# A change to a kernel

A Trainium2 kernel in raw Bass. Each change is traced through the code before it is run; then its result is given, and at the end why.

## The inputs

From the reference program:

~~~python
D_MODEL = 1024
BATCH = 1
SEQ = 512
DEPTH = 1
DEC_BATCH = 1
DEC_SEQ = 1024
PAST_LEN = 128
D_RWKV = 512
RWKV_HEAD = 64
RWKV_HEADS = D_RWKV // RWKV_HEAD
W_LORA = 32
A_LORA = 32
G_LORA = 96
GN_EPS = 64e-5
C_CONV = 512
CONV_W = 31
LN_EPS = 1e-5
N_BRANCHES = 2
N_EXPERTS = 16
D_FF_EXPERT = 1024
CAPACITY_FACTOR = 2
RMS_EPS = 1e-6
RWKV_COLS = 3 * D_RWKV + 2 * W_LORA + 2 * A_LORA + G_LORA
IN_COLS = RWKV_COLS + 2 * C_CONV + N_BRANCHES * D_MODEL
kernel_name = "hybrid_rwkv7_conformer_ec_moe_encoder"
_drawn_inputs = setup_inputs
def setup_inputs(seed: int = 0) -> dict:
    key = jax.random.key(seed)
    ks = jax.random.split(key, 32)
    L, D, E, F = DEPTH, D_MODEL, N_EXPERTS, D_FF_EXPERT
    f32 = jnp.float32
    nrm = lambda k, shape, s: jax.random.normal(k, shape, f32) * s
    return {
        "x_prompt": nrm(ks[0], (BATCH, SEQ, D), 1.0),
        "x_sample": nrm(ks[1], (DEC_BATCH, DEC_SEQ, D), 1.0),
        "norm_mix": 1.0 + nrm(ks[2], (L, D), 0.05),
        "w_in": nrm(ks[3], (L, D, IN_COLS), D ** -0.5),
        "shift_mu_prev": jax.random.uniform(ks[4], (L, RWKV_COLS), f32, 0.0, 0.5),
        "shift_mu_next": jax.random.uniform(ks[5], (L, RWKV_COLS), f32, 0.0, 0.5),
        "decay_w0": jax.random.uniform(ks[6], (L, 2, D_RWKV), f32, -5.0, -1.0),
        "decay_up": nrm(ks[7], (L, 2, W_LORA, D_RWKV), 0.1),
        "iclr_a0": nrm(ks[8], (L, 2, D_RWKV), 0.1),
        "iclr_up": nrm(ks[9], (L, 2, A_LORA, D_RWKV), 0.1),
        "gate_up": nrm(ks[10], (L, G_LORA, D_RWKV), G_LORA ** -0.5),
        "k_k": 0.85 + nrm(ks[11], (L, D_RWKV), 0.05),
        "k_a": 1.0 + nrm(ks[12], (L, D_RWKV), 0.05),
        "r_k": nrm(ks[13], (L, RWKV_HEADS, RWKV_HEAD), 0.1),
        "lnx_w": 1.0 + nrm(ks[14], (L, D_RWKV), 0.05),
        "lnx_b": nrm(ks[15], (L, D_RWKV), 0.02),
        "w_o_rwkv": nrm(ks[16], (L, D_RWKV, D), D_RWKV ** -0.5),
        "dw_kernel": nrm(ks[17], (L, CONV_W, C_CONV), CONV_W ** -0.5),
        "dw_bias": nrm(ks[18], (L, C_CONV), 0.02),
        "conv_ln_w": 1.0 + nrm(ks[19], (L, C_CONV), 0.05),
        "conv_ln_b": nrm(ks[20], (L, C_CONV), 0.02),
        "w_o_conv": nrm(ks[21], (L, C_CONV, D), C_CONV ** -0.5),
        "w_out": nrm(ks[22], (L, D, D), D ** -0.5),
        "norm_ffn": 1.0 + nrm(ks[23], (L, D), 0.05),
        "router_w": nrm(ks[24], (L, D, E), D ** -0.5),
        "router_b": nrm(ks[25], (L, E), 0.01),
        "exp_w_gate": nrm(ks[26], (L, E, D, F), D ** -0.5),
        "exp_w_up": nrm(ks[27], (L, E, D, F), D ** -0.5),
        "exp_w_down": nrm(ks[28], (L, E, F, D), F ** -0.5),
        "norm_final": 1.0 + nrm(ks[29], (D,), 0.05),
    }
def setup_inputs(seed=0):
    import zlib
    import numpy as np
    out = dict(_drawn_inputs(seed))
    spreads = {}
    factors = {'decay_up': 4.592,
     'iclr_a0': 3.725,
     'k_k': 3.644,
     'k_a': 2.898,
     'lnx_w': 3.434,
     'lnx_b': 7.835,
     'dw_bias': 4.051,
     'conv_ln_b': 5.72,
     'router_b': 25.484,
     'conv_ln_w': 3.485,
     'norm_ffn': 2.703}
    for name, (base, spread) in spreads.items():
        noise = np.random.default_rng([zlib.crc32(name.encode()), seed]).standard_normal(out[name].shape)
        drawn = base * np.exp(spread * noise) if base else spread * noise
        out[name] = __import__('jax').numpy.asarray(drawn.astype(out[name].dtype))
    for name, factor in factors.items():
        out[name] = (out[name] * factor).astype(out[name].dtype)
    return out
~~~

## The kernel

This version passes the check below. Parts that the changes do not touch are left out, as marked.

~~~python
import numpy as np
import concourse.bass as bass
from concourse import mybir
from contextlib import ExitStack
F32 = mybir.dt.float32
U32 = mybir.dt.uint32
F32R = mybir.dt.float32r
ALU = mybir.AluOpType
ACT = mybir.ActivationFunctionType
AXIS = mybir.AxisListType
P = 128
D = 1024
KD = D // P
# ... lines 14 to 16 left out
NB = T // BLK
DR = 512
HEADS, HD = 8, 64
HP = DR // P
# ... lines 21 to 24 left out
CT = CC // P
TAPS = 31
PAD = TAPS // 2
E = 16
FF = 1024
CAP = [2 * T_PROMPT // E, 2 * T_SAMPLE // E]
CH = 64
NCH = T // CH
# ... lines 33 to 54 left out
for _name, _n in (("mask_a", 4 * HD), ("mask_b", 4 * HD), ("mask_y", 2 * HD), ("level", 2 * HD),
                  ("own", 4), ("ident_pair", HD), ("eye", 16 * 16), ("keep", 2 * NCH)):
# ... lines 57 to 59 left out
def constants():
# ... lines 61 to 70 left out
    for d in range(2):
        after = t[:, None] > t[None, :] if d == 0 else t[:, None] < t[None, :]
# ... lines 73 to 75 left out
        keep = np.ones((P, NCH))
        keep[:, T_PROMPT // CH - 1 if d == 0 else T_PROMPT // CH] = 0
        put("keep", keep, d * NCH)
    for n, b in enumerate((16, 32)):
        row, col = t[:, None] // b, t[None, :] // b
        put("level", np.tile((row % 2 == 0) & (col == row + 1), (2, 1)), n * HD)
# ... lines 82 to 115 left out
    g.banks = ctx.enter_context(nc.psum_tensor("bank", [P, 8 * BLK], F32))
    g.bank = [g.banks[:, i * BLK:(i + 1) * BLK] for i in range(8)]
# ... lines 118 to 173 left out
def taps_at(s):
    for i, at in enumerate(GROUP_AT):
        n = s - at - 5
        if 0 <= n:
            first = [0, 3, 7, 11, 15, 19, 23, 27, 31] if i < CT - 1 else [0, 3, 7, 11, 15, 20, 26, 31]
            if n + 1 < len(first):
                return [(i, tap) for tap in range(first[n], first[n + 1])]
# ... lines 181 to 244 left out
def scan_front(nc, a, g):
# ... lines 246 to 254 left out
    bank = g.bank
# ... lines 256 to 291 left out
    def products(pe, d, j, first, second):
# ... lines 293 to 295 left out
        for hp in L4:
            for r in ROWS:
                if d == 0:
                    nc.tensor.matmul(bank[first][r, hp * P:(hp + 1) * P], KB[d][u][r, hp, 1, c],
                                     AR[d][u][r, hp, :, c], start=True, stop=True)
                else:
                    nc.tensor.matmul(bank[first][r, hp * P:hp * P + CH], KB[d][u][r, hp, 1, c],
# ... lines 303 to 371 left out
def project(nc, a, g, block, e):
    with ExitStack() as ctx:
# ... lines 374 to 427 left out
        bank = lambda t, b: g.bank[3 * (t % 2) + b]
# ... lines 429 to 549 left out
        def _(pe):
# ... lines 551 to 559 left out
            def first(t, b, k):
# ... lines 561 to 566 left out
            def part(t, b, ks):
                for k in ks:
                    if t == 0 and k % 2 == 0:
                        pe.wait_ge(h_split, 4 * b + k // 2 + 1)
                    mm = first(t, b, k)
# ... lines 572 to 1061 left out
MIX_TILES = 2 * KD
QT = BLK // P
def scan(nc, a, g, block, e):
    with ExitStack() as ctx:
# ... lines 1066 to 1109 left out
        bank = g.bank
# ... lines 1111 to 1524 left out
        def _(dve):
            tt = nc.vector.tensor_tensor
            ident = mk("ident_pair").unsqueeze(1).to_broadcast([P, HP, HD])
            def started():
                for d in DIRS:
                    for par, r in enumerate(ROWS):
                        keep = mk("keep", d * NCH, NCH)[r, :].unsqueeze(2).to_broadcast([HD, NCH, HP])
                        tt(decay[:, d, :, :, par], g.ends[r, d, :, :].rearrange("p h c -> p c h"), keep, ALU.mult)\
# ... lines 1533 to 1687 left out
def mixing(nc, a, g):
    SLOTS = MIX_TILES * NB
    SEG = 2 * E
    with ExitStack() as ctx:
# ... lines 1692 to 1720 left out
        top, top_p = sb("x_top", [48, CAP[1]]), sb("x_top_p", [48, CAP[0]])
        place, place_p = sb("x_place", [48, CAP[1]], U32), sb("x_place_p", [48, CAP[0]], U32)
        first, first_p = sb("x_first", [48, CAP[1]]), sb("x_first_p", [48, 2 * CAP[0]])
# ... lines 1724 to 1749 left out
        far_row = sem("x_far_row")
# ... lines 1751 to 1763 left out
        score_bank = g.bank[7]
# ... lines 1765 to 1774 left out
        squares_at = lambda j: (range(j - KD - 3, j - KD - 2) if KD + 3 <= j < MIX_TILES - 1 else
                                range(4, KD - 1) if j == MIX_TILES - 1 else ())
        with nc.Block() as block:
            @block.sync
            def _(sp):
                def load_w(s):
                    if s >= 2:
                        sp.wait_ge(w_split, s - 1)
                    sp.dma_start(w[s % 2], a["w_mix"][s % MIX_TILES, :, :]).then_inc(w_in[s % 2], 16)
# ... lines 1784 to 1826 left out
                for s in range(SLOTS):
                    n, j = divmod(s, MIX_TILES)
# ... lines 1829 to 1858 left out
            def _(pool):
# ... lines 1860 to 1882 left out
                def fetch_far():
                    pool.wait_ge(far_row, 1)
# ... lines 1885 to 1887 left out
                    pool.indirect_dma_start(g.tokens[1][:], None, g.h2_far, bass.IndirectOffsetOnAxis(ap=g.row[1][:], axis=0))\
                      .then_inc(g.fetched, 16)
                def fetch_near():
# ... lines 1891 to 1893 left out
                    pool.indirect_dma_start(g.tokens[0][:, 0:D // 2], None, g.h2.rearrange("t (x c) -> (t x) c", x=2),
                                            bass.IndirectOffsetOnAxis(ap=g.row[0][:], axis=0)).then_inc(g.fetched, 16)
# ... lines 1896 to 1902 left out
                pool.dma_start(norm[:], a["norms"][0:1, :].to_broadcast([P, D])).then_inc(c_in, 16)
                for i in range(CT):
                    conv_low(0, i)
                low(0)
                low(1)
                for s in range(SLOTS):
                    n, j = divmod(s, MIX_TILES)
                    if s + 1 < SLOTS and by_pool(s + 1):
                        if not by_pool(s):
                            pool.wait_ge(w_split, s + 1)
                        low(s + 1)
                    if n + 1 < NB:
                        if 3 <= j < 3 + QT:
                            both(n + 1, j - 3)
                        if 5 <= j < 5 + QT:
                            shift_extra(n + 1, j - 5)
                        if KD + 1 <= j < KD + 1 + QT:
                            weigh(n + 1, j - KD - 1)
                    else:
                        for o in squares_at(j):
                            if o >= 1:
                                fold_square(o)
                pool.wait_ge(c_in, 48)
                fetch_far()
                for q in range(QT):
                    x_norm(NB - 1, q)
                fetch_near()
            @block.tensor
            def _(pe):
                def gate_up(n, q):
                    pe.wait_ge(sg_in, 16 * (n + 1))
                    if n == 0 and q == 0:
                        pe.wait_ge(gup_in, 16)
                    if q >= 2:
                        pe.wait_ge(done, QT * n + q - 1)
                    elif n >= 2:
                        pe.wait_ge(*((x_copied, QT * (n - 1)) if q == 0 else (filled, n - 1)))
                    elif n == 1:
                        pe.wait_ge(done, QT * n - 1 + q)
                    nc.tensor.matmul(gate_bank(q)[:], sg[:, cols(q)], gup[:], start=True, stop=True).then_inc(gate, 1)
                def turn(n, q):
                    t = QT * n + q
                    pe.wait_ge(done, t + 1)
                    if q == 0 and n >= 2:
                        pe.wait_ge(x_copied, QT * (n - 1))
                    if t >= 1:
                        pe.wait_ge(y_split, t)
                    for hp in range(HP):
                        mm = nc.tensor.transpose(turn_bank[:, cols(hp)], ya[q][:, cols(hp)], g.c("ident"))
                    mm.then_inc(turned, 1)
                def mean(n):
                    pe.wait_ge(cv_in, 16 * n)
                    if n >= 2:
                        pe.wait_ge(lg_copied, n - 1)
                    for i in range(CT):
                        mm = nc.tensor.matmul(small_bank[:], g.c("ones"), cv[:, i, :], start=(i == 0),
                                              stop=(i == CT - 1))
                    mm.then_inc(c_mean, 1)
                def var(n):
                    pe.wait_ge(c_centred, CT * n)
                    for i in range(CT):
                        pe.wait_ge(c_squared, later(n, i) + 1)
                        mm = nc.tensor.matmul(small_bank[:], g.c("ones"), sq[i][:], start=(i == 0), stop=(i == CT - 1))
                    mm.then_inc(c_var, 1)
                def logits(n, half):
                    pe.wait_ge(x_done, KD * n + 4 * half + 4)
                    if half == 0:
                        pe.wait_ge(c_rooted, min(n + 1, NB - 1))
                        if n == NB - 1:
                            pe.wait_ge(lg_copied, NB - 1)
                    for group in range(4):
                        k = 4 * half + group
                        mm = nc.tensor.matmul(small_bank[2 * E * group:2 * E * group + 2 * E, :], rw_wide[:, k, :], xt[:, k, :],
                                              start=(half == 0), stop=(half == 1))
                    if half == 1:
                        mm.then_inc(scored, 1)
                def turn_logits(n):
                    pe.wait_ge(lg_copied, n + 1)
                    if n + 1 < NB:
                        pe.wait_ge(done, QT * (n + 2))
                    else:
                        pe.wait_ge(filled, n)
                        pe.wait_ge(kept, 1)
                    for q in range(QT):
                        mm = nc.tensor.matmul(score_bank[:, q * E:(q + 1) * E], lgt[:, cols(q)], add_groups[:],
                                              start=True, stop=True)
                    mm.then_inc(lg_turned, 1)
                def turn_x(n, q):
                    pe.wait_ge(x_done, KD * (n + 1))
                    out = x_bank
                    if n == NB - 1:
                        out = end_bank(q)
                        pe.wait_ge(x_copied, QT * n + max(q - 1, 0))
                    elif q >= 1:
                        pe.wait_ge(x_copied, QT * n + q)
                    else:
                        pe.wait_ge(done, QT * (n + 2))
                        pe.wait_ge(y_split, QT * (n + 2))
                    for k in range(KD):
                        mm = nc.tensor.transpose(out[:, cols(k)], xt[:, k, cols(q)], g.c("ident"))
                    mm.then_inc(x_turned, 1)
                def sum_squares(last):
                    if last:
                        pe.wait_ge(x_tile_squared, KD)
                    else:
                        pe.wait_ge(x_folded, KD - 2)
                        pe.wait_ge(x_copied, QT * (NB - 1))
                    v = square_at(KD - 1) if last else sq[3]
                    for q in range(QT):
                        out = last_bank if last else sum_bank
                        mm = nc.tensor.matmul(out[:, q:q + 1], v[:, cols(q)], g.c("ones", 0, 1), start=True,
                                              stop=True)
                    mm.then_inc(x_summed, 1)
                def turn_aff(n):
                    pe.wait_ge(weighed, n + 1)
                    for q in range(QT):
                        mm = nc.tensor.transpose(score_bank[0:E, cols(q)], aff[:, q, :], g.c("ident"))
                    mm.then_inc(aff_t, 1)
                def turn_picks(n, best, where):
                    slots, r = CAP[n], slice(SEG * n, SEG * n + E)
                    pe.wait_ge(picked, 2 - n)
                    ident = g.c("ident", at=SEG * n, n=E, rows=r)
                    nc.tensor.transpose(score_bank[0:slots, 0:E], best[r, :], ident)
                    nc.tensor.transpose(score_bank[:, E:2 * E], where[r, :], ident).then_inc(picked_t, 1)
                def product(out, s, at, high, low, first, last, k):
                    c = slice(at * P, (at + 1) * P)
                    nc.tensor.matmul(out[:], w_high[s % 2][:, c], high[:, k, :], start=first, stop=False)
                    nc.tensor.matmul(out[:], w_high[s % 2][:, c], low[:, k, :], start=False, stop=False)
                    return nc.tensor.matmul(out[:], w_low[s % 2][:, c], high[:, k, :], start=False, stop=last)
                def branch_c(s, n, j):
                    pe.wait_ge(w_split, s + 1)
                    if j >= 2:
                        pe.wait_ge(ab_read, KD * n + j - 1)
                    elif n >= 1:
                        pe.wait_ge(x_done, KD * (n - 1) + (6, 8)[j])
                    for i in range(CT):
                        if j == 0:
                            pe.wait_ge(c_split, CT * n + i + 1)
                        mm = product(ab_bank(j)[1], s, HP + i, c_high, c_low, i == 0, i == CT - 1, i)
                    mm.then_inc(halves, 1)
                def branch_y(s, n, j):
                    if j == 0:
                        pe.wait_ge(y_split, QT * (n + 1))
                    for k in range(HP):
                        mm = product(ab_bank(j)[0], s, k, y_high, y_low, k == 0, k == HP - 1, k)
                    mm.then_inc(tiles, 1)
                def out(s, n, o):
                    pe.wait_ge(w_split, s + 1)
                    if o < 4:
                        pe.wait_ge(ab_read, KD * n + (7, 8)[o // 2])
                    else:
                        pe.wait_ge(x_done, KD * n + o - 3)
                    for k in range(KD):
                        if o == 0:
                            if k == KD - 1 and n + 1 < NB:
# ... lines 2058 to 2065 stand in the diff
                gate_up(0, 0)
                gate_up(0, 1)
                turn(0, 0)
                gate_up(0, 2)
                turn(0, 1)
                gate_up(0, 3)
                turn(0, 2)
                branch_c(0, 0, 0)
                turn(0, 3)
                branch_c(1, 0, 1)
                for s in range(SLOTS):
                    n, j = divmod(s, MIX_TILES)
                    more, back = n + 1 < NB, n >= 1
                    if j < KD:
                        if s >= 2:
                            branch_c(s, n, j)
                        branch_y(s, n, j)
                        if j == 0 and back:
                            logits(n - 1, 1)
                        if j < QT and back:
                            turn_x(n - 1, j)
                        if j == 1 and back:
                            turn_logits(n - 1)
                        if j == 2 and more:
                            mean(n + 1)
                        if j == 6 and back:
                            turn_aff(n - 1)
                        if j == 4 and more:
                            var(n + 1)
                    else:
                        o = j - KD
                        out(s, n, o)
                        if o == (4 if more else 6):
                            pe.wait_ge(rw_done, 2)
                            logits(n, 0)
                        if more:
                            if 3 <= o < 3 + QT:
                                turn(n + 1, o - 3)
# ... lines 2104 to 2109 stand in the diff
                turn_logits(n)
                turn_x(n, 0)
                turn_x(n, 1)
                turn_aff(n)
                turn_x(n, 2)
                turn_x(n, 3)
                turn_picks(0, top_p, first_p)
            @block.scalar
            def _(act):
                def high(s):
                    act.wait_ge(w_in[s % 2], 16 * (s // 2 + 1))
                    if s >= 2:
                        act.wait_ge(tiles, s - 1)
                    nc.scalar.activation(w_high[s % 2][:], w[s % 2], ACT.Copy).then_inc(w_high_done, 1)
                def mix_high(n, j):
                    i = KD * n + j
                    act.wait_ge(mixed, i + 1)
                    if n >= 1 and j == 0:
                        act.wait_ge(tiles, MIX_TILES * n)
                    nc.scalar.activation(m_high[:, j, :], ga[i % 3][:], ACT.Copy).then_inc(m_high_done, 1)
                def conv_squares(n):
                    for i in range(CT):
                        act.wait_ge(c_centred, later(n, i) + 1)
                        if n >= 2:
                            act.wait_ge(summed, QT * (n - 1))
                        nc.scalar.activation(sq[i][:], cv[:, i, :], ACT.Square).then_inc(c_squared, 1)
                def conv_root(n):
                    act.wait_ge(c_var, n)
                    nc.scalar.activation(cinv[:], small_bank[:], ACT.Sqrt, bias=g.c("eps", 2, 1), scale=1.0 / CC)\
                      .then_inc(c_rooted, 1)
                def conv_silu(n):
                    for i in range(CT):
                        act.wait_ge(c_normed, later(n, i) + 1)
                        nc.scalar.activation(cv[:, i, :], cv[:, i, :], ACT.Silu, bias=g.v("conv_ln_b", i),
                                             scale=g.v("conv_ln_w", i)).then_inc(c_silu, 1)
                def conv_high(n):
                    if n >= 1:
                        act.wait_ge(tiles, MIX_TILES * (n - 1) + KD)
                    for i in range(CT):
                        if n >= 1:
                            act.wait_ge(c_silu, later(n, i) + 1)
                        nc.scalar.activation(c_high[:, i, :], cv[:, i, :], ACT.Copy).then_inc(c_high_done, 1)
                def square(n, q):
                    act.wait_ge(centred, later(n, q) + 1)
                    act.wait_ge(c_var, n)
                    nc.scalar.activation(sq[q][:], ya[q][:], ACT.Square).then_inc(squared, 1)
                def root(n, q):
                    act.wait_ge(summed, later(n, q) + 1)
                    nc.scalar.activation(small[q][:, 2, :], small[q][:, 1, :], ACT.Sqrt, bias=g.c("eps", 1, 1),
                                         scale=1.0 / HD).then_inc(rooted, 1)
                def y_top(n, q):
                    act.wait_ge(turned, QT * n + q + 1)
                    if n >= 1 and q == 0:
                        act.wait_ge(tiles, MIX_TILES * (n - 1) + KD)
                    nc.scalar.activation(y_high[:, :, cols(q)], turn_bank.rearrange("p (h c) -> p h c", c=P), ACT.Copy)\
                      .then_inc(y_high_done, 1)
                def logits_out(n):
                    act.wait_ge(scored, n + 1)
                    nc.scalar.activation(lgt[:], small_bank[:], ACT.Copy).then_inc(lg_copied, 1)
                def x_square(n, q):
                    t = QT * n + q
                    act.wait_ge(x_turned, t + 1)
                    if n >= 1 and q == 0:
                        act.wait_ge(weighed, n)
                    if t >= 2:
                        act.wait_ge(h_stored[q % 2], 16 * (t // 2))
                    nc.scalar.activation(h[q % 2][:], x_bank, ACT.Square, accum_out=rs[:, 0, q:q + 1]).then_inc(x_squared, 1)
                def x_copy(n, q):
                    t = QT * n + q
                    act.wait_ge(x_squared, t + 1)
                    if t >= 2:
                        act.wait_ge(x_stored[q % 2], 16 * (t // 2))
                        act.wait_ge(h_done, t - 1)
                    nc.scalar.activation(x[q % 2][:], x_bank, ACT.Copy).then_inc(x_copied, 1)
                def x_root(n, q):
                    act.wait_ge(x_squared, QT * n + q + 1)
                    nc.scalar.activation(rs[:, 1, q:q + 1], rs[:, 0, q:q + 1], ACT.Sqrt, bias=g.c("eps", 0, 1),
                                         scale=1.0 / D).then_inc(x_rooted, 1)
                def tile_square(o):
                    n = NB - 1
# ... lines 2190 to 2231 left out
                for s in range(SLOTS):
                    n, j = divmod(s, MIX_TILES)
# ... lines 2234 to 2279 left out
                act.wait_ge(tiles, MIX_TILES * (NB - 1) + KD)
                nc.scalar.activation(g.first_high[:], g.ahead[0][:], ACT.Copy).then_inc(g.w_high_done, 1)
            @block.vector
            def _(dve):
                ch = Chain(dve, dve_step)
                tt, ts, stt = nc.vector.tensor_tensor, nc.vector.tensor_scalar, nc.vector.scalar_tensor_tensor
                def mix(n, j):
# ... lines 2287 to 2291 left out
                    dve.wait_ge(tiles, MIX_TILES * n + j + 1)
# ... lines 2293 to 2303 left out
                def add_x(n, o):
                    i = KD * n + o
                    dve.wait_ge(tiles, MIX_TILES * n + KD + o + 1)
# ... lines 2307 to 2370 left out
                def soften(n):
# ... lines 2372 to 2374 left out
                    ch.link(tt(lg[:], score_bank[:, 0:QT * E].rearrange("p (q e) -> p q e", e=E), per(2), ALU.mult))
# ... lines 2376 to 2383 left out
                def fill(n):
                    dve.wait_ge(aff_t, n + 1)
                    if n < NB - 1:
                        ins = nc.vector.tensor_copy((score[tail, :], score[lead, :])[n], score_bank[0:E, :])
                    else:
                        half = BLK // 2
                        nc.vector.tensor_copy(score_p[lead, :], score_bank[0:E, 0:half])
                        ins = nc.vector.tensor_copy(score_p[tail, :], score_bank[0:E, half:BLK])
# ... lines 2392 to 2397 left out
                def join(best, where, first, pick, rest, diff, here, far, width):
                    back = slice(None, None, -1)
                    slots = where.shape[1]
                    twice = lambda v: v.unsqueeze(1).to_broadcast([E, first.shape[1] // slots, slots])
                    places = first[here, :].rearrange("p (x c) -> p x c", c=slots)
                    ch.link(nc.vector.tensor_copy(first[pairs, 0:slots], where[pairs, :]))
                    ch.link(nc.vector.tensor_copy(rest[here, :], best[far, :]))
                    ch.link(tt(pick[here, :], best[here, :], rest[here, back], ALU.is_ge))
                    ch.link(tt(best[here, :], best[here, :], rest[here, back], ALU.max))
                    ch.link(nc.vector.tensor_copy(rest[here, :], first[far, 0:slots]))
                    ch.link(stt(diff[here, :], rest[here, back], float(width), first[here, 0:slots], ALU.add, ALU.subtract))
                    ch.link(tt(diff[here, :], diff[here, :], pick[here, :], ALU.mult))
                    stt(places, twice(rest[here, back]), float(width), twice(diff[here, :]), ALU.add, ALU.subtract)\
                        .then_inc(picked, 1)
                def keep(n):
                    dve.wait_ge(picked_t, 2 - n)
                    r = slice(0, CAP[n])
                    if n == 0:
                        ts(g.pair[:], score_bank[:, E:2 * E], 2.0, g.c("pair_sum", HD, 1), ALU.mult, ALU.add)
                    nc.vector.tensor_copy(g.gate[r, n, :], score_bank[r, 0:E])
                    ts(g.index[r, n, :], score_bank[r, E:2 * E], float(T_PROMPT * n), None, ALU.add).then_inc(kept, 1)
                pairs, lead, tail = slice(0, 48), slice(0, E), slice(SEG, SEG + E)
                dve.wait_ge(g.s_const, 32)
                finish(0, 0)
                finish(0, 1)
                for q in range(2, QT):
                    y_rest(0, q - 2)
                    finish(0, q)
                y_rest(0, 2)
                y_rest(0, 3)
                dve.wait_ge(c_in, 48)
                ch.link(nc.vector.memset(rw_wide[:], 0.0))
                tt(rw_wide[:, :, 0:E], rw[:], g.vec[:, VEC["norm_ffn"][0]:VEC["norm_ffn"][0] + KD].unsqueeze(2)
                   .to_broadcast([P, KD, E]), ALU.mult).then_inc(rw_done, 1)
                nc.vector.tensor_reduce(add_groups[:], g.c("ident").rearrange("p (g e) -> p e g", g=4)[:, 0:E, :], AXIS.X,
                                        ALU.add).then_inc(rw_done, 1)
                nc.vector.memset(score[:], -1.0)
                ch.link(nc.vector.memset(score_p[:], -1.0))
                for s in range(SLOTS):
                    n, j = divmod(s, MIX_TILES)
                    more, back = n + 1 < NB, n >= 1
                    if j == 0 and back:
                        add_x(n - 1, KD - 1)
                    elif 1 <= j <= KD:
                        mix(n, j - 1)
                    elif j > KD:
                        add_x(n, j - KD - 1)
                    if s >= 1 and s + 1 < SLOTS and not by_pool(s + 1):
                        low(s + 1)
                    if 1 <= j <= KD:
                        mix_low(n, j - 1)
                    if back:
                        if 1 <= j < 1 + QT:
                            x_invert(n - 1, j - 1)
                            x_norm(n - 1, j - 1)
                        if j == 4:
                            soften(n - 1)
                        if j == 5:
                            weights(n - 1)
                        if j == 7:
                            fill(n - 1)
                    if more:
                        if j == 3:
                            conv_centre(n + 1)
                        if j == 5:
                            conv_invert(n + 1)
                        if j in (6, 7):
                            conv_normalise(n + 1, 2 * (j - 6), 2 * (j - 6) + 2)
                        if 4 <= j < 4 + QT:
                            add_bonus(n + 1, j - 4)
                        at = j - KD
                        if 4 <= at < 4 + QT:
                            y_rest(n + 1, at - 4)
                        if 1 <= at <= QT:
                            variance(n + 1, at - 1)
                        if 0 <= at < QT:
                            centre(n + 1, at)
                        if 1 <= at <= QT:
                            normalise(n + 1, at - 1)
                        if 2 <= at < 2 + QT:
                            finish(n + 1, at - 2)
                        if at in (6, 7):
                            for i in range(2):
                                conv_low(n + 1, 2 * (at - 6) + i)
                    elif j >= KD:
                        rounds = range(3 * (j - KD), min(3 * (j - KD) + 3, CAP[1] // 8))
                        dve.wait_ge(filled, n)
                        for m in rounds:
# ... lines 2486 to 2497 stand in the diff
                fill(n)
                dve.wait_ge(filled, NB)
                for m in range(CAP[0] // 8):
                    pick_eight(score_p, top_p, place_p, pairs, m)
                join(top_p, place_p, first_p, pick_p, rest_p, diff_p, lead, tail, BLK // 2)
                keep(0)
                dve.wait_ge(kept, 2)
                nc.vector.tensor_copy(g.row[0][:], g.pair[:, 0:1]).then_inc(g.rows_ready, 1)
def experts(nc, a, g):
    SLOTS = CAP[0] + CAP[1]
    UNITS, RING = 12, 6
    with ExitStack() as ctx:
        sb = lambda name, shape, dt=F32: ctx.enter_context(nc.sbuf_tensor(name, shape, dt))
        sem = nc.alloc_semaphore
        w = g.ahead + [sb(f"e_w{n}", [P, 2048]) for n in range(len(g.ahead), RING)]
        w_high = [g.first_high] + [sb(f"e_w_high{n}", [P, 2048], F32R) for n in range(1, RING)]
        w_low = [sb(f"e_w_low{n}", [P, 2048], F32R) for n in range(RING)]
        xe = g.tokens
        tokens_p = xe[0][:, 0:D // 2]
        h2_halves = g.h2.rearrange("t (x c) -> (t x) c", x=2)
        xt = sb("e_xt", [P, KD, 2, SLOTS], F32R)
        hid_parts = sb("e_hid_parts", [P, KD, 2 * SLOTS], F32R)
        fold = sb("e_fold", [CAP[0], D])
        hid = [sb(f"e_hid{j}", [P, SLOTS]) for j in range(2)]
        sums = [sb(f"e_sums{j}", [P, 2, SLOTS]) for j in range(2)]
        act_ = [sb(f"e_act{j}", [P, SLOTS]) for j in range(2)]
        ye = [sb(f"e_y{n}", [CAP[n], D]) for n in range(2)]
        row = g.row
        last_row = [sb(f"e_last_row{n}", [CAP[n], 1], U32) for n in range(2)]
        put = [sb(f"e_put{n}", [CAP[n], 1], U32) for n in range(2)]
        wt = [sb(f"e_wt{n}", [CAP[n], 1]) for n in range(2)]
        w_in = g.w_ahead + [sem(f"e_w_in{n}") for n in range(len(g.ahead), RING)]
        turned, x_high, x_split = (sem(f"e_{n}") for n in ("turned", "x_high", "x_split"))
        rows_ready, fetched, w_high_done, w_split = g.rows_ready, g.fetched, g.w_high_done, sem("e_w_split")
        up_done, copied, summed, silu_done, hid_done, hid_high_done, hid_split = (
            sem(f"e_{n}") for n in ("up_done", "copied", "summed", "silu_done", "hid_done", "hid_high_done", "hid_split"))
        down_done, scaled, added, weights_ready, folded, joined = (
            sem(f"e_{n}") for n in ("down_done", "scaled", "added", "weights_ready", "folded", "joined"))
        FT = FF // P
        NT, LAST = T // P, E - 1
        x_out = [w[t // 2][:, (t % 2) * D:(t % 2 + 1) * D] for t in range(NT)]
        norm, junk = sb("e_norm", [P, D]), sb("e_junk", [P, D])
        stats = sb("e_stats", [P, NT + 2, 4])
        x_in, norm_in, gathered, stored, put_out = (
            [sem(f"e_x_in{t}") for t in range(NT)], sem("e_norm_in"), sem("e_gathered"), sem("e_stored"), sem("e_put_out"))
        squared, rooted, inverted, normed = (sem(f"e_{n}") for n in ("squared", "rooted", "inverted", "normed"))
        merged, row_squared, row_rooted, row_inverted, row_normed = (
            sem(f"e_{n}") for n in ("merged", "row_squared", "row_rooted", "row_inverted", "row_normed"))
        def upcoming(e, n):
            return (e, n) if n < UNITS else (e + 1, n - UNITS)
        with nc.Block() as block:
            @block.sync
            def _(sp):
                def load(e):
                    for n in range(UNITS):
                        if not isinstance(e, int) or n >= RING:
                            apart(sp, g, w_split, e * UNITS + (n - RING + 1))
                        if isinstance(e, int) and e == 0 and n < 2:
                            continue
                        if isinstance(e, int) and e == 0 and n == 2:
                            sp.wait_ge(fetched, 32)
                        sp.dma_start(w[n % RING][:], a["ew"][e, n, :, :]).then_inc(w_in[n % RING], 16)
                repeat(sp, E, load)
                sp.dma_start(norm[:], a["norms"][1:2, :].to_broadcast([P, D])).then_inc(norm_in, 16)
                sp.wait_ge(added, LAST * 32)
                for t in range(NT):
                    if t % 2 == 0:
                        sp.wait_ge(w_split, LAST * UNITS + RING + t // 2 + 1)
                    sp.dma_start(x_out[t], g.xacc[t * P:(t + 1) * P, :]).then_inc(x_in[t], 16)
                for t in range(NT):
                    sp.wait_ge(normed, t + 1)
                    sp.dma_start(a["out"][t * P:(t + 1) * P, :], x_out[t]).then_inc(stored, 16)
                sp.wait_ge(stored, 16 * NT)
                sp.wait_ge(put_out, 32)
            @block.gpsimd
            def _(pool):
                def fetch(e):
                    apart(pool, g, rows_ready, e + 1)
                    apart(pool, g, turned, 4 * e)
                    pool.indirect_dma_start(tokens_p, None, h2_halves, bass.IndirectOffsetOnAxis(ap=row[0][:], axis=0))\
                      .then_inc(fetched, 16)
                    pool.indirect_dma_start(xe[1][:], None, g.h2_far, bass.IndirectOffsetOnAxis(ap=row[1][:], axis=0))\
# ... lines 2580 to 2603 left out
            def _(pe):
                def product(out, left, right, first, last):
                    nc.tensor.matmul(out, left[0], right[0], start=first, stop=False)
# ... lines 2607 to 2766 left out
            def _(dve):
                tt = nc.vector.tensor_tensor
                def rows(e):
                    dve.wait_ge(fetched, e * 32)
                    nc.vector.tensor_copy(row[0][:], g.pair[:, bass.ds(e, 1)])
                    nc.vector.tensor_copy(row[1][:], g.far[:, bass.ds(e, 1)]).then_inc(rows_ready, 1)
# ... lines 2773 to 2886 left out
def encoder(nc, a):
# ... lines 2888 to 2891 left out
    with ExitStack() as ctx:
        allocate(nc, ctx, g)
        with ExitStack() as mix:
            keep = lambda name, shape: ctx.enter_context(nc.sbuf_tensor(name, shape, F32))
            g.ends = keep("ends", [P, 2, HP, NCH])
            g.bonus = keep("bonus", [P, T // P, HEADS])
            def share_tiles():
                g.gate = ctx.enter_context(nc.sbuf_tensor("gate", [P, 2, E], F32, side="right"))
                g.index = ctx.enter_context(nc.sbuf_tensor("index", [P, 2, E], U32, side="right"))
                g.far = ctx.enter_context(nc.sbuf_tensor("far", [P, E], U32, side="right"))
# ... lines 2902 to 2919 left out
            g.ahead = [keep(f"ahead{n}", [P, 2048]) for n in range(2)]
            g.tokens = [keep(f"tokens{n}", [P, D]) for n in range(2)]
            g.first_high = ctx.enter_context(nc.sbuf_tensor("first_high", [P, 2048], F32R))
            g.row = [ctx.enter_context(nc.sbuf_tensor(f"row{n}", [P, 1], U32)) for n in range(2)]
            g.rows_ready, g.fetched, g.w_high_done = (
                ctx.enter_context(nc.semaphore(n)) for n in ("rows_ready", "fetched", "w_high_done"))
# ... lines 2926 to 2983 left out
~~~

## The check

Each version is built for the chip and then run in the instruction-level simulator with its race detector on. The run must end, and the outputs must be finite and agree with the reference within bounds. A version can fail by a data race, a semaphore race, a deadlock, NaN or inf, wrong values, a read of memory that it has not written, or a refusal by the build. The simulator fills memory that was never written with NaN and refuses most reads of bytes that still belong to an earlier tile.

## Change 1, to the kernel above

~~~diff
--- before.py
+++ after.py
@@ -2058,8 +2058,6 @@
                                 for q in range(2):
                                     gate_up(n + 1, q)
                             pe.wait_ge(m_split, KD * n + k + 1)
-                        if o == KD - 1 and k == KD // 2 and n == NB - 1:
-                            turn_picks(1, top, first)
                         mm = product(out_bank(o), s, k, m_high, m_low, k == 0, k == KD - 1, k)
                     mm.then_inc(tiles, 1)
                 pe.wait_ge(g.s_const, 32)
@@ -2104,6 +2102,7 @@
                             if o in (3, 4):
                                 gate_up(n + 1, o - 1)
                 n = NB - 1
+                turn_picks(1, top, first)
                 sum_squares(False)
                 logits(n, 1)
                 sum_squares(True)
@@ -2486,12 +2485,11 @@
                             pick_eight(score, top, place, pairs, m)
                         if j == MIX_TILES - 2:
                             join(top, place, first, pick, rest, diff, tail, lead, BLK)
-                        if j == MIX_TILES - 1:
-                            keep(1)
-                            nc.vector.tensor_copy(g.far[:], score_bank[:, E:2 * E])
-                            nc.vector.tensor_copy(g.row[1][:], score_bank[:, E:E + 1]).then_inc(far_row, 1)
                 n = NB - 1
                 add_x(n, KD - 1)
+                keep(1)
+                nc.vector.tensor_copy(g.far[:], score_bank[:, E:2 * E])
+                nc.vector.tensor_copy(g.row[1][:], score_bank[:, E:E + 1]).then_inc(far_row, 1)
                 inverts()
                 soften(n)
                 weights(n)
~~~

### Trace

1. The diff, hunk by hunk.
 - PE, `out`: the call `turn_picks(1, top, first)` at `o == KD - 1`, `k == KD // 2` of the last block goes. It touches `score_bank` (`g.bank[7]`), `picked`, `picked_t`.
 - PE, tail: the same call now stands after the slot loop, ahead of `sum_squares(False)`.
 - DVE: `keep(1)` and the copies into `g.far` and `g.row[1]` leave slot `j == MIX_TILES - 1` and now follow `add_x(n, KD - 1)`. They touch `score_bank`, `kept`, `far_row`, `g.gate`, `g.index`.

2. Constants: T = 1536 and BLK is 512 (one bank of fp32), so NB = 3, QT = 4, KD = 8, MIX_TILES = 16, SLOTS = 48 and CAP = [64, 128]. In the tail n = 2.

3. Does the PE move deadlock? `turn_picks(1)` waits `picked >= 1`. `join` supplies it in DVE slot j = 14 of the last block, which precedes the final `add_x`. That `add_x` waits `tiles >= 16*2 + 8 + 7 + 1 = 48`, which the last `out` posts before the moved call. DVE then reaches `keep(1)`, which waits `picked_t >= 1`, posted by the second transpose. No cycle appears: PE needs only the earlier `join`, and DVE needs `tiles` 48 and then the transposes.

4. Do the transposes overwrite unread data in bank 7? The previous contents are the block-1 affinities, read by `fill(1)` at j = 7. DVE program order puts `fill` before the rounds, which also wait `filled`, and `join` follows. `picked >= 1` therefore closes that read before the PE write.

5. Are the operands still legal and filled? Shapes are unchanged: `score_bank[0:128, 0:16]` and `[:, 16:32]`, with `top` and `first` written by `pick_eight` and `join`. `g.row[1]` is still written before `far_row`, and Pool still waits `far_row >= 1` before the gather. The gather only comes later.

6. What protects bank 7 until DVE has finished reading? The new DVE order is:
 - `add_x(2, 7)`, whose completion makes up the last `x_done` count (its body is left out, but `logits` waits `x_done` at KD*n + 8 = 24);
 - `ts(g.index[r, n, :], score_bank[r, E:2 * E], ...).then_inc(kept, 1)`;
 - `tensor_copy(g.far[:], score_bank[:, E:2 * E])`;
 - `tensor_copy(g.row[1][:], score_bank[:, E:E + 1]).then_inc(far_row, 1)`.
 The `kept` increment fires before two further reads of `score_bank`.

7. The next PE writer is `turn_logits(2)`: it waits `lg_copied >= 3`, `filled >= 2` and `kept >= 1`, then writes `score_bank[:, q * E:(q + 1) * E]` for q = 0..3, columns 0 to 63. Trip q = 1 writes columns 16 to 31, exactly what both copies read. Do these waits cover the copies? `kept` does not: it is met by the index instruction. `filled >= 2` is older.

8. Could `lg_copied >= 3` cover them? It comes from `logits_out(2)` on ACT, after `scored >= 3`, after `logits(2, 1)` on PE, which waits `x_done >= 24`. In the old code `add_x(2, 7)` stood behind both copies in the DVE queue, so the 24th `x_done` implied them; the Trainium skill's TensorE/PSUM page describes the DVE queue as strict FIFO. The printed old `kept >= 1` was thus enough only together with that order. In the new code `x_done` 24 is posted before `keep(1)`, so the chain no longer passes the copies.

9. Do other PE waits on the way help? `sum_squares(False)` waits `x_folded >= 6` and `x_copied >= 8`; `sum_squares(True)` waits `x_tile_squared >= 8`. These come from the residual tiles, squared and folded, not from `g.far` or `g.row[1]`. `far_row` is awaited only by Pool in the printed code, and its `fetch_far` sits after its `fold_square` work. `inverts()` follows the copies on DVE, but it consumes sums and no printed PE wait before `turn_logits` depends on it. Part of the ACT tail is left out; an edge there from `inverts` to `logits_out` is not shown.

10. The conflict, then: PE may write bank 7 after `kept` while DVE still reads it for `g.far` and `g.row[1]`. The Trainium skill's PSUM page says two engines on one bank and quadrant at once raise a collision, and colliding reads return wrong data. The slack from `logits` and the ACT copy is time, not an ordering.

11. Remaining place: `keep(0)` later takes `kept` to 2 and DVE waits it before `g.row[0]`; the count still agrees.

12. Forecast: deadlock and stale operands close. The missing order between the two `score_bank` copies and `turn_logits(2)` does not, and it exists on every schedule, whether or not the times overlap. The race detector should report a data race on PSUM bank 7. Wrong `g.far` values would need actual overlap and rank below it.

Verdict before the run: it fails with a data race (chance of passing: 12 in 100).

### Result

The version failed with a data race.

~~~text
PsumBankConflict: PSUM bank conflict (core 0): PE WRITE(bank) and the earlier DVE READ(bank) both use PSUM bank 7, partitions 0-31, and nothing orders them: the earlier instruction is DVE instruction #1322 and engine PE is only synchronized with DVE instructions through #1320.
Prior Instruction I-19109 : DVE TensorCopy out=[dt.uint32@row1_set:[[1, 128], [1, 1]]] in=[dt.float32@bank_set+3600:[[4096, 128], [1, 1]]]  update:S[x_far_row]++1
Current Instruction I-17774 :  PE Matmult wait:S[x_kept]>=1 out=[dt.float32@bank_set+3584:[[4096, 128], [1, 16]]] in=[dt.float32@x_add_groups_set:[[16, 128], [1, 16]], dt.float32@x_lgt_set:[[512, 128], [1, 128]]] start_tensor_calc=True stop_tensor_calc=True tile_size=(128, 128) tile_position=(0, 0) 
~~~

## Trying a fix

Steps 7, 8 and 10 found it: DVE #1322 is the `g.row[1]` copy at `bank_set+3600`, column 16 of bank 7; `kept` proves only #1320. The Matmult at +3584 is `turn_logits(2)`. It must wait on `far_row`, the last reader's increment.

~~~diff
--- before.py
+++ after.py
@@ -1983,5 +1983,5 @@
                     else:
                         pe.wait_ge(filled, n)
-                        pe.wait_ge(kept, 1)
+                        pe.wait_ge(far_row, 1)
                     for q in range(QT):
                         mm = nc.tensor.matmul(score_bank[:, q * E:(q + 1) * E], lgt[:, cols(q)], add_groups[:],
~~~

`far_row` is posted by the third DVE read, so PE is ordered after the index instruction and both copies before it writes bank 7. No deadlock follows: DVE needs `picked_t`, which the moved `turn_picks(1, top, first)` posts earlier in the PE queue. `far_row` rises only once, so Pool's wait is unaffected. The remaining risk is a left-out line that relied on `x_done` 24 following the copies; the earlier tail writes raised no report, which makes that unlikely. Chance of passing: 90 in 100.

The patched version passed the check.

The pass confirms that a wait on `far_row` orders PE behind DVE's reads of the bank; the patched version was not run on a chip. It cures the fault: the `kept` wait is replaced, and DVE order covers it. All that goes is PE's freedom to write earlier. The forecast's "third DVE read" is wrong: `keep(1)` reads twice, for `g.gate` and `g.index`, so `far_row` sits on the fourth.

## Why change 1 failed

Accesses by two engines to one 32-partition quadrant of a PSUM bank must be ordered, whichever bytes they touch; the message names bank 7, partitions 0-31. Before the change, the reads stood ahead of `add_x(2, 7)` in the DVE stream, and PE came behind them through `x_done` 24, likely posted there. The PSUM page says that accesses by two engines which overlap in time in one bank and quadrant collide, and colliding readers mostly get wrong data.

The trace in hindsight. The forecast was right. Steps 6 and 8 decided it, with step 7's finding that `kept` does not cover the copies.

Step 7 is false in "exactly what both copies read": `score_bank[:, E:E + 1]` reads column 16 only, while the `g.far` copy reads 16 to 31. The reported pair is the q = 0 matmul, on columns 0 to 15, against that single-column read, so the shared bank mattered and not shared bytes. Step 10 named the bank rule.

Steps 6, 8 and 9 rest partly on left-out bodies: `add_x`, `inverts` and the ACT tail. The first result settles the doubt in step 9: no edge there orders PE past the index instruction.

To carry over. When an access of a PSUM bank moves later on one engine, find which semaphore increments the next access by another engine to the same bank and quadrant really waits for, directly or through other engines, and check that one of them is ordered after the last moved access; an order that came only through another instruction's place in an engine's stream can vanish with the move.
